# A change to a kernel

A Trainium2 kernel in Tile. Each change is traced through the code before it is run; then its result is given, and at the end why.

## The inputs

From the reference program:

~~~python
D_MODEL = 1024
BATCH = 1
SEQ = 512
DEPTH = 1
DN_HEADS = 4
DN_HEAD_DIM = 128
DN_WIDTH = DN_HEADS * DN_HEAD_DIM
CONV_WIDTH = 4
CHUNK = 64
SWA_HEADS = 8
SWA_KV_HEADS = 2
SWA_GROUP = SWA_HEADS // SWA_KV_HEADS
SWA_HEAD_DIM = 64
SWA_WIDTH = SWA_HEADS * SWA_HEAD_DIM
SWA_KV_WIDTH = SWA_KV_HEADS * SWA_HEAD_DIM
WINDOW = 128
MIX_WIDTH = DN_WIDTH + SWA_WIDTH
IN_SIZES = (3 * DN_WIDTH, DN_WIDTH, DN_HEADS, DN_HEADS, SWA_WIDTH, SWA_KV_WIDTH, SWA_KV_WIDTH)
IN_COLS = sum(IN_SIZES)
N_EXPERTS = 32
TOP_K = 4
D_FF = D_MODEL
SWIGLU_ALPHA = 1.702
SWIGLU_LIMIT = 7.0
MOE_BLOCK = 128
EPS = 1e-6
NEG = -1e30
DEPTH_2 = 2
GRID_W = 64
CTX_LEN = 256
Q_BLOCK = 128
ROPE_BASE = 10000.0
NEG_INF = -1e30
MLA_HEADS = 8
MLA_NOPE = 64
MLA_ROPE = 32
MLA_V = 64
MLA_Q_RANK = 256
MLA_KV_RANK = 256
GQA_HEADS = 8
GQA_KV_HEADS = 2
GQA_DIM = 64
WIN_HEADS = 8
WIN_KV_HEADS = 2
WIN_DIM = 64
CONV_CH = 512
CONV_K = 3
AB_MIX = MLA_HEADS * MLA_V + GQA_HEADS * GQA_DIM
AB_IN = sum(AB_SPLIT)
def setup_inputs(seed=0):
    out = dict(first_inputs(seed))
    for name, value in second_inputs(seed + 1).items():
        if name != "x":
            out[name + "_2"] = value
    return out
def setup_inputs(seed=0):
    import zlib
    import numpy as np
    out = dict(_drawn_inputs(seed))
    spreads = {}
    factors = {'norm1_w': 3.921,
     'dn_norm_w': 4.838,
     'q_norm_w': 8.0,
     'k_norm_w': 8.0,
     'sinks': 120.196,
     'b_router': 3.209,
     'b_up': 23.116,
     'b_down': 28.417,
     'mla_cq_gain_2': 8.0,
     'mla_ckv_gain_2': 3.037,
     'mla_q_gain_2': 8.0,
     'mla_k_gain_2': 8.0,
     'gqa_q_gain_2': 8.0,
     'gqa_k_gain_2': 8.0,
     'win_q_gain_2': 8.0,
     'win_k_gain_2': 8.0,
     'win_sink_2': 8.0,
     'norm2_w': 3.029}
    for name, (base, spread) in spreads.items():
        noise = np.random.default_rng([zlib.crc32(name.encode()), seed]).standard_normal(out[name].shape)
        drawn = base * np.exp(spread * noise) if base else spread * noise
        out[name] = jnp.asarray(drawn.astype(out[name].dtype))
    for name, factor in factors.items():
        out[name] = (out[name] * factor).astype(out[name].dtype)
    return out
~~~

## The kernel

This version passes the check below. Parts that the changes do not touch are left out, as marked.

~~~python
import math
from contextlib import ExitStack
import numpy as np
import concourse.bass as bass
import concourse.tile as tile
from concourse import mybir
from concourse.bass import ds
from concourse.masks import make_identity
F32 = mybir.dt.float32
F32R = mybir.dt.float32r
BF16 = mybir.dt.bfloat16
I32 = mybir.dt.int32
AF = mybir.ActivationFunctionType
OP = mybir.AluOpType
# ... lines 15 to 17 left out
P = 128
D = 1024
S = 512
NT = S // P
KT = D // P
# ... lines 23 to 26 left out
class Net:
# ... lines 28 to 33 left out
    def pool(self, name, bufs, side=None):
        return self.tc.tile_pool(name=name, bufs=bufs, side=side, reuse_waits="tile")
    def psum(self, name, bufs, side=None):
# ... lines 37 to 47 left out
    def rstd_pow(self, out, ss, scale, eps):
        nc = self.nc
        nc.gpsimd.tensor_scalar(out, ss, scale, eps, op0=OP.mult, op1=OP.add)
        nc.gpsimd.tensor_tensor(out, out, self.mhalf[: out.shape[0], : out.shape[1]], OP.pow)
    def split(self, hi, lo, src, eng=None):
        self.nc.scalar.activation(hi, src, AF.Copy)
        (eng or self.nc.vector).tensor_sub(lo, src, r32(hi))
    def wload(self, pool, src, kt, n, tag="raw"):
        raw = pool.tile([P, kt, n], F32, tag=tag, name="raw")
        self.nc.sync.dma_start(raw, src.rearrange("(k p) c -> p k c", p=P))
        return raw
    def wsplit(self, pool, raw, kt, n, eng=None):
        hi = pool.tile([P, kt, n], F32R, tag="whi", name="whi")
        lo = pool.tile([P, kt, n], F32R, tag="wlo", name="wlo")
        self.split(hi, lo, raw.rearrange("p (k c) -> p k c", k=kt) if len(raw.shape) == 2 else raw, eng)
        return hi, lo
    def mm3(self, ps, a, b, start, stop):
        nc = self.nc
        nc.tensor.matmul(ps, a[0], b[0], start=start, stop=False)
        nc.tensor.matmul(ps, a[0], b[1], start=False, stop=False)
        nc.tensor.matmul(ps, a[1], b[0], start=False, stop=stop)
    def setup(self):
        nc, c, A = self.nc, self.consts, self.A
        rows = c.tile([P, P], F32, name="vrows")
        q = nc.scalar
        q.dma_start(rows[0:8, :], A["c"].rearrange("o (r p) -> (o r) p", p=P))
        q.dma_start(rows[8:16, :], A["c_2"].rearrange("o (r p) -> (o r) p", p=P))
        q.dma_start(rows[16:24, :], A["c_ctx_2"].rearrange("(r p) -> r p", p=P))
        q.dma_start(rows[24:72, :], A["conv_w"].rearrange("l t (b p) -> (l t b) p", p=P))
        q.dma_start(rows[72:84, :], A["conv_w_2"].rearrange("l t (b p) -> (l t b) p", p=P))
        q.dma_start(rows[84:85, :], A["dn_norm_w"])
        q.dma_start(rows[85:93, :], A["norm1_w"].rearrange("o (r p) -> (o r) p", p=P))
        q.dma_start(rows[93:109, :], A["b_ada"][0:1, 0 : 2 * D].rearrange("o (r p) -> (o r) p", p=P))
        self.ident = c.tile([P, P], F32, name="ident")
        make_identity(nc, self.ident)
# ... lines 83 to 86 left out
        with self.tc.tile_pool(name="pset", bufs=1, space=PSUM, reuse_waits="tile") as ps:
            pt = ps.tile([P, P], F32, name="pt")
            nc.tensor.transpose(pt[:, :109], rows[:109, :], self.ident[:109, :109])
# ... lines 90 to 99 left out
    def ada_acc(self, pool, raws, c0, bufs=None, rest=None):
        nc, A = self.nc, self.A
        acc = pool.tile([P, 512], F32, tag="adaacc", name="adaacc", bufs=bufs)
        for half in range(2):
            raw = self.wload(raws, A["w_ada"][0, half * 512 : (half + 1) * 512, c0 : c0 + 512], 4, 512)
            for k in range(4):
                kk = half * 4 + k
                c = self.cs[:, kk : kk + 1]
                if kk == 0:
                    nc.vector.tensor_scalar(acc, raw[:, k, :], c, None, op0=OP.mult)
                elif kk < 6 or rest is None:
                    nc.vector.scalar_tensor_tensor(acc, raw[:, k, :], c, acc, op0=OP.mult, op1=OP.add)
                else:
                    if kk == 6:
                        rp = rest.tile([1, 512], F32, tag="cl", name="rp")
                    nc.tensor.matmul(rp, c, raw[:, k, :], start=kk == 6, stop=kk == 7)
# ... lines 116 to 120 left out
    def mixer(self, keep, x1, modd):
        tc, nc, A = self.tc, self.nc, self.A
        kp = keep.enter_context(self.pool("keepA", 1, side="right"))
        hTh = kp.tile([P, KT, S], F32R, tag="hTh", name="hTh")
        hTl = kp.tile([P, KT, S], F32R, tag="hTl", name="hTl")
        with ExitStack() as ctx:
# ... lines 127 to 131 left out
            with ExitStack() as c2:
                acc_p = c2.enter_context(self.psum("psA", 3))
                tp_p = c2.enter_context(self.psum("psT", 3))
                cl_p = c2.enter_context(self.psum("psL", 2))
                raws = c2.enter_context(self.pool("rawA", 4))
                wp = c2.enter_context(self.pool("wA", 2))
                with self.pool("h1", 2) as hp:
                    self.adaln1(hp, raws, tp_p, cl_p, hTh, hTl)
# ... lines 140 to 143 left out
                for c0, n in ((2048, 264), (2312, 256), (2568, 256)):
                    raw = self.wload(raws, w_in[:, c0 : c0 + n], KT, n)
                    w = self.wsplit(wp, raw, KT, n, eng=nc.gpsimd)
                    for t in range(NT):
                        ps = acc_p.tile([P, 512], F32, tag="acc", name="ps")
                        tt = slice(t * P, (t + 1) * P)
                        for k in range(KT):
                            self.mm3(ps[:, :n], (hTh[:, k, tt], hTl[:, k, tt]), (w[0][:, k, :], w[1][:, k, :]),
                                     k == 0, k == KT - 1)
                        nc.scalar.activation(SW[:, t, c0 - 2048 : c0 - 2048 + n], ps[:, :n], AF.Copy)
                rest = self.ada_rest(cv, raws, cl_p, modd)
                for u in (2, 3, 0, 1, 4, 5, 6, 7):
                    raw = self.wload(raws, w_in[:, u * 256 : (u + 1) * 256], KT, 256)
                    w = self.wsplit(wp, raw, KT, 256, eng=nc.gpsimd)
                    for b in range(2):
                        blk = 2 * u + b
                        bs = slice(b * P, (b + 1) * P)
                        ps = acc_p.tile([P, 512], F32, tag="acc", name="ps")
                        for k in range(KT):
                            self.mm3(ps, (w[0][:, k, bs], w[1][:, k, bs]), (hTh[:, k, :], hTl[:, k, :]),
                                     k == 0, k == KT - 1)
                        if blk < 12:
                            self.conv_silu(cv, tp_p, ps, blk, QKV, dn["ss"])
# ... lines 167 to 172 left out
            mT = [kp.tile([P, KT, S], F32R, tag=n, name="m" + n[1:]) for n in ("hTh", "hTl")]
            late, early = ExitStack(), ExitStack()
            M = {"raw": late.enter_context(self.pool("rawM", 2, side="right")),
                 "s": late.enter_context(self.pool("m2", 1, side="right")),
                 "ps": late.enter_context(self.psum("psM", 1, side="right"))}
            with ExitStack() as c2:
# ... lines 179 to 191 left out
                O = self.out_fetch(early, A["w_out"][0], "right")
                xp = early.enter_context(self.pool("xO", 1, side="right"))
                xs = []
                for t in range(NT):
                    xt = xp.tile([P, D], F32, name=f"xo{t}")
                    nc.sync.dma_start(xt, A["x"][0, t * P : (t + 1) * P, :])
                    xs.append(xt)
                for o in "hcgd":
                    for _ in gens[o]:
                        pass
                self.mods2(M, modd, 0)
        def mix(put):
            self.out_proj(O, xs, *mT, modd, x1, put)
            early.close()
        def fill():
            self.mods2(M, modd, 1)
            late.close()
            keep.close()
        return mix, fill
    def adaln1(self, hp, raws, tp_p, cl_p, hTh, hTl):
        nc, A = self.nc, self.A
        ss = hp.tile([P, NT], F32, name="ss", bufs=1)
        xs = []
        for t in range(NT):
            xt = hp.tile([P, D], F32, tag="xt", name="xt", bufs=4)
            nc.scalar.dma_start(xt, A["x"][0, t * P : (t + 1) * P, :])
            scr = hp.tile([P, D], F32, tag="scr", name="scr", bufs=1)
            nc.scalar.activation(scr, xt, AF.Square, accum_out=ss[:, t : t + 1])
            xs.append(xt)
        rstd = hp.tile([P, NT], F32, name="rstd", bufs=1)
        xT = hp.tile([P, KT, S], F32, name="xT", bufs=1)
        for t in range(NT):
            self.rstd_pow(rstd[:, t : t + 1], ss[:, t : t + 1], 1.0 / D, EPS)
            dg = hp.tile([P, P], F32, tag="dg", name="dg")
            nc.vector.tensor_scalar(dg, self.ident, rstd[:, t : t + 1], None, op0=OP.mult)
            for j in range(2):
                tp = tp_p.tile([P, 4, P], F32, tag="tp", name="tp")
# ... lines 229 to 234 left out
        def modulate(j):
            jj = slice(4 * j, 4 * j + 4)
            for row in (1, 0):
                acc = accs[j, row]
                cl = cl_p.tile([P, 512], F32, tag="cl", name="cl")
                for i in range(4):
                    ii = slice(i * P, (i + 1) * P)
# ... lines 242 to 250 left out
            for k in range(4 * j, 4 * j + 4):
                a, b = ab[:, 0, k : k + 1], ab[:, 1, k : k + 1]
                nc.scalar.activation(hTh[:, k, :], xT[:, k, :], AF.Identity, scale=a, bias=b)
                nc.vector.tensor_scalar(xT[:, k, :], xT[:, k, :], a, b, op0=OP.mult, op1=OP.add)
                nc.vector.tensor_sub(hTl[:, k, :], xT[:, k, :], r32(hTh[:, k, :]))
# ... lines 256 to 258 left out
    def ada_rest(self, hp, raws, ps_p, modd):
        nc, A = self.nc, self.A
        for i, row in enumerate((2, 4, 3, 5)):
            for j in range(2):
# ... lines 263 to 269 left out
                nc.sync.dma_start(modd[12 + i : 13 + i, j * 512 : (j + 1) * 512], mb)
                yield
    def to_channels(self, tp_p, ht, hTh, hTl, t):
        nc = self.nc
        for j in range(KT // 4):
            tp = tp_p.tile([P, 4, P], F32, tag="tp", name="tp")
            for i in range(4):
                k = 4 * j + i
                nc.tensor.transpose(tp[:, i, :], ht[:, k * P : (k + 1) * P], self.ident)
            hi = hTh[:, 4 * j : 4 * j + 4, t * P : (t + 1) * P]
            nc.scalar.activation(hi, tp, AF.Copy)
            nc.vector.tensor_sub(hTl[:, 4 * j : 4 * j + 4, t * P : (t + 1) * P], tp, r32(hi))
    def conv_silu(self, cv, tp_p, ps, blk, QKV, ss):
# ... lines 283 to 294 left out
        tp = tp_p.tile([P, NT, P], F32, tag="tp", name="tp")
        for t in range(NT):
            nc.tensor.transpose(tp[:, t, :], y[:, t * P : (t + 1) * P], self.ident)
# ... lines 298 to 302 left out
    def swa_consts(self, c1):
# ... lines 304 to 314 left out
        for h in range(8):
            nc.gpsimd.tensor_scalar(sl[:, h, :], self.ident, 2.0 ** (-(h + 1)), None, op0=OP.mult)
        identb = c1.tile([P, P], BF16, name="identb")
        nc.gpsimd.tensor_copy(identb, self.ident)
# ... lines 319 to 326 left out
    def swa(self, ctx, SC, SW, mTh, mTl):
# ... lines 328 to 344 left out
        W = {
            "identb": identb, "npt": 256, "nq": 4, "batch": 2, "serial": True, "st": c1,
# ... lines 347 to 349 left out
            "tp": lambda: s_p.tile([P, 4, P], F32, tag="s", name="tp"),
# ... lines 351 to 356 left out
        tp = W["tp"]()
        for t in range(NT):
            nc.tensor.transpose(tp[:, t, :], SW[:, t, 520:648], self.ident)
        self.k_stacks(tp, KH, KL, slice(0, S))
        def unit(t):
# ... lines 362 to 364 left out
            tt = slice(t * P, (t + 1) * P)
            def prep():
                u["q"] = c1.tile([P, 4, 2, P], F32R, tag="QS", name="QS")
                tp = W["tp"]()
                for j in range(4):
                    nc.tensor.transpose(tp[:, j, :], SW[:, t, 8 + 128 * j : 136 + 128 * j], self.ident)
                self.q_stacks(tp, u["q"])
            def qk(sp, g, b):
                h = 4 * g + b
                q = u["q"][:, h // 2, h % 2, :]
                keys = slice((t + 1) * P - n, (t + 1) * P)
# ... lines 376 to 385 left out
            def done(g, acc, f):
# ... lines 387 to 390 left out
                kt = 4 + 2 * g
                self.split(mTh[:, kt : kt + 2, tt], mTl[:, kt : kt + 2, tt], f2)
# ... lines 393 to 441 left out
    def dn_gates(self, sp, c1, ps_p, SW, dn):
        nc, A = self.nc, self.A
        H = 4
        sh = [P, NT, H]
# ... lines 446 to 450 left out
        xx = c1.tile(sh, F32, name="xx", bufs=1)
        nc.vector.tensor_add(xx, SW[:, :, 0:4], ab[:, 1:2, :].to_broadcast(sh))
        beta = sp.tile(sh, F32, name="beta")
        nc.scalar.activation(beta, SW[:, :, 4:8], AF.Tanh, scale=0.5)
        nc.vector.tensor_scalar(beta, beta, 1.0, 0.5, op0=OP.add, op1=OP.mult)
        e = c1.tile(sh, F32, name="e", bufs=1)
# ... lines 457 to 459 left out
        s = c1.tile(sh, F32, name="s", bufs=1)
# ... lines 461 to 495 left out
    def deltanet(self, ctx, dn, QKV, ZS, mTh, mTl):
        nc = self.nc
        H = 4
# ... lines 499 to 515 left out
        def turn(src):
            tp = ps("tp")
            for h in range(H):
                nc.tensor.transpose(tp[:, h, :], src[:, h, :], self.ident)
            return tp
        def prelude(t):
# ... lines 522 to 544 left out
            kk = ps("kk")
# ... lines 546 to 572 left out
            rp = ps("kk")
# ... lines 574 to 589 left out
        def solve(u):
            up, wp = ps("kk"), ps("gb")
# ... lines 592 to 597 left out
        def chunks(u):
# ... lines 599 to 628 left out
            tt = slice(t * P, (t + 1) * P)
# ... lines 630 to 662 left out
    def moe(self, mix, fill, x1, modd, h2d, Yd, beside=(), after=None):
        tc, nc, A = self.tc, self.nc, self.A
        NE = self.NE
        with ExitStack() as ctx:
# ... lines 667 to 687 left out
            with c2:
# ... lines 689 to 718 left out
                def turn(blocks, i):
                    nat = self.NAT[blocks[0][0]]
                    return [(cap, idx, self.tokens(pools, xg, cap, nat, tags[i][n]))
                            for n, (cap, idx, xg) in enumerate(blocks)]
                cur, ahead = turn(prep(order[0]), 0), prep(order[1])
                down, beside = None, iter(beside)
                def step():
# ... lines 726 to 770 left out
    def route(self, c1, mix, modd, h2d):
# ... lines 772 to 794 left out
        with ExitStack() as ctx:
            hp = ctx.enter_context(self.pool("h2", 2))
            acc_p = ctx.enter_context(self.psum("psR", 2))
            tp_p = ctx.enter_context(self.psum("psRT", 2))
# ... lines 799 to 801 left out
            nw = hp.tile([P, D], F32, tag="ht", name="nw")
# ... lines 803 to 822 left out
            def put(t, xt):
                ht = hp.tile([P, D], F32, tag="ht", name="ht")
                nc.scalar.activation(ht, xt, AF.Square, accum_out=ss[:, t : t + 1])
                self.rstd_pow(rstd[:, t : t + 1], ss[:, t : t + 1], 1.0 / D, EPS)
                ht = hp.tile([P, D], F32, tag="ht", name="ht")
# ... lines 828 to 832 left out
                    tp = tp_p.tile([P, 4, P], F32, tag="tp", name="tp")
# ... lines 834 to 914 left out
        ip = pools["tp"].tile([P, 512], F32, tag="tp", name="ip")
# ... lines 916 to 972 left out
            tp = pools["tp"].tile([P, 512], F32, tag="tp", name="tp")
# ... lines 974 to 979 left out
    def expert_mm(self, raws, pools, tab, blocks, pick, src, c0, b0):
# ... lines 981 to 992 left out
        for q in range(4):
            raw = raws.tile([P, 2, D], F32, tag="raw", name="raw")
            nc.sync.dma_start(raw, src[q * 256 : (q + 1) * 256, c0 : c0 + D].rearrange("(k p) c -> p k c", p=P))
            for k in range(2):
                kk = 2 * q + k
# ... lines 998 to 1043 left out
                tp = pools["tp"].tile([P, 4, P], F32, tag="tp", name="tp")
# ... lines 1045 to 1056 left out
        py = self.expert_mm(raws, pools, tab, blocks, pick, w_dn, 0, 2 * D)
# ... lines 1058 to 1140 left out
    def combine(self, cp, x1, Yd, g2, t):
        nc = self.nc
        rows = Yd[4 * t * P : 4 * (t + 1) * P, :].rearrange("(p k) d -> p k d", k=4)
        ys = []
        for i in range(4):
            ys.append(cp.tile([P, D], F32, tag="y4", name="y4", bufs=6))
            nc.sync.dma_start(ys[i], rows[:, i, :])
        xt = cp.tile([P, D], F32, tag="xt", name="xt")
# ... lines 1149 to 1160 left out
    def mods2(self, M, modd, i):
        nc, A = self.nc, self.A
        for j in range(6):
            cc = slice(j * 512, (j + 1) * 512)
            mb = M["s"].tile([2, 512], F32, tag="mb", name="mb")
            nc.sync.dma_start(mb, A["mod_b_2"][i : i + 1, cc].to_broadcast([2, 512]))
            ps = M["ps"].tile([2, 512], F32, tag="mps", name="mps")
            for half in range(2):
                raw = self.wload(M["raw"], A["mod_w_2"][i, half * 512 : (half + 1) * 512, cc], 4, 512)
                for k in range(4):
                    kk = 4 * half + k
                    nc.tensor.matmul(ps, self.cs[:, 8 + kk : 17 + kk : 8], raw[:, k, :], start=(kk == 0),
                                     stop=(kk == KT - 1))
            nc.vector.tensor_add(mb, ps, mb)
            nc.sync.dma_start(modd[6 * i + j // 2 : 6 * i + j // 2 + 4 : 3, (j % 2) * 512 : (j % 2) * 512 + 512], mb)
    def proj_tok(self, raws, wp, acc_p, w, cols, hTh, hTl, nt, put):
        for c0, n in cols:
            raw = self.wload(raws, w[:, c0 : c0 + n], KT, n)
            ws = self.wsplit(wp, raw, KT, n)
            for t in range(nt):
                tt = slice(t * P, (t + 1) * P)
# ... lines 1182 to 1186 left out
    def proj_ch(self, raws, wp, acc_p, w, c0, hTh, hTl, nt, put):
        raw = self.wload(raws, w[:, c0 : c0 + 256], KT, 256)
        ws = self.wsplit(wp, raw, KT, 256)
# ... lines 1190 to 1197 left out
    def context(self, modd, kv):
# ... lines 1199 to 1201 left out
        with ExitStack() as ctx:
# ... lines 1203 to 1220 left out
                    raw = W["raw"].tile([P, 1024], F32, tag="raw", name="raw")
# ... lines 1222 to 1224 left out
            def weights(W):
                raw, sz, m = W["next"]
                fetch(W)
                hi = W["w"].tile([P, 1024], F32R, tag="whi", name="whi")[:, :sz]
                lo = W["w"].tile([P, 1024], F32R, tag="wlo", name="wlo")[:, :sz]
# ... lines 1230 to 1234 left out
            def rows(W, kt, m, x, put, k0=0):
                accs = [W["acc"].tile([P, 512], F32, tag="acc", name="acc")[:, :m] for _ in range(2)]
                kc = min(kt, 4 if m <= 256 else 2)
                for q in range(0, kt, kc):
                    yield
                    hi, lo = weights(W)
                    for k in range(kc):
                        for t in range(2):
                            tt = slice(t * P, (t + 1) * P)
# ... lines 1244 to 1247 left out
            def adaln(W, load, row, sc, sh, x):
# ... lines 1249 to 1251 left out
                for t in range(2):
                    xt = load(t)
                    st = np_.tile([P, 2], F32, tag="ast", name="ast", bufs=2)
                    ht = flat("s4")
                    nc.scalar.activation(ht, xt, AF.Square, accum_out=st[:, 0:1])
                    self.rstd_pow(st[:, 1:2], st[:, 0:1], 1.0 / D, EPS)
                    ht = flat("s4")
# ... lines 1259 to 1286 left out
            sc, sh = flat("s0"), flat("s1")
            def load(t):
                xt = flat(f"s{2 + t}")
# ... lines 1290 to 1300 left out
            for u in range(4):
                accs = [W["acc"].tile([P, 512], F32, tag="acc", name="acc")[:, :n] for _ in range(2)]
                for q in (0, 4):
                    yield
                    hi, lo = weights(W)
# ... lines 1306 to 1315 left out
            st = np_.tile([P, 2, 4], F32, name="cst")
            for c in range(2):
                def put_c(ps, t, c=c):
# ... lines 1319 to 1321 left out
                    CC = np_.tile([P, 256], F32, tag="CC", name="CC")
                    nc.vector.scalar_tensor_tensor(CC, ps, st[:, t, 2 + c : 3 + c], cg[:, c * 256 : c * 256 + 256],
                                                   op0=OP.mult, op1=OP.mult)
                    tp = W["tp"].tile([P, 4, P], F32, tag="tp", name="tp")
                    for k in range(2):
                        nc.tensor.transpose(tp[:, k, :], CC[:, k * P : (k + 1) * P], self.ident)
                    tt = slice(t * P, (t + 1) * P)
# ... lines 1329 to 1377 left out
                "tp": lambda: tp.tile([P, 4, P], F32, tag="tp", name="tp"),
# ... lines 1379 to 1415 left out
            def mla(j):
# ... lines 1417 to 1430 left out
                def qk(sp, i, t):
                    tt = slice(i * 512 + t * P, i * 512 + (t + 1) * P)
                    kk = slice(i * 512 + 2 * P, i * 512 + 4 * P)
                    hi, lo = u["kq"]
                    self.mm3(sp[:, :n], (hi[:, tt], lo[:, tt]), (hi[:, kk], lo[:, kk]), True, True)
                    return sp[:, :n]
                def times(x, eng=nc.vector):
                    eng.tensor_mul(GT[0][:, j, :], x[:, 0:2].rearrange("p a b -> p (a b)"), GT[0][:, j, :])
# ... lines 1439 to 1447 left out
            for i in range(2):
                self.split(mT[0][:, 4 * i : 4 * i + 4, :], mT[1][:, 4 * i : 4 * i + 4, :], GT[i])
            xc = []
            for t in range(2):
                x = flat(f"s{2 + t}")
                nc.sync.dma_start(x, cx[t * P : (t + 1) * P, :])
                xc.append(x)
            gr = flat("s0")
            nc.scalar.dma_start(gr, modd[5:6, :].to_broadcast([P, D]))
            for c in range(4):
                def put_o(ps, t, c=c):
                    cc = slice(c * 256, c * 256 + 256)
# ... lines 1460 to 1462 left out
                yield from rows(W, KT, 256, mT, put_o)
# ... lines 1464 to 1470 left out
            yield from rows(W, KT, 256, hT, put_k)
# ... lines 1472 to 1520 left out
    def attend_steps(self, W, units):
# ... lines 1522 to 1525 left out
        for n, u in enumerate(units):
            s1, s3 = [], []
            if u is not None:
                u["pt"] = {}
                u["st"] = W["st"].tile([P, 3, 2 * W["nq"]], F32, tag="st", name="st", bufs=3)
# ... lines 1531 to 1556 left out
    def att_scores(self, W, u, i, b, m=1):
# ... lines 1558 to 1562 left out
        nm = u["st"][:, 0, c : c + m]
# ... lines 1564 to 1567 left out
        for x in range(m):
            pt = W["pt"].tile([P, W["npt"]], F32, tag="pt", name="pt")
            nc.scalar.activation(pt[:, :n], s[x], AF.Exp, bias=nm[:, x : x + 1],
                                 accum_out=u["st"][:, 1, c + x : c + x + 1])
            u["pt"][i, b + x] = pt
    def att_sums(self, W, u):
        nc = self.nc
        n = 2 * W["nq"]
        den, es = u["st"][:, 1, :], u["st"][:, 2, :]
        if "sink" in u:
            nc.vector.tensor_add(es, u["sink"][:, 0, :], u["st"][:, 0, :])
# ... lines 1579 to 1581 left out
        d3 = W["st"].tile([P, 3, n], BF16, tag="d3", name="d3", bufs=2)
# ... lines 1583 to 1594 left out
    def att_values(self, W, u, i, k):
        nc = self.nc
        nq = W["nq"]
        if k == 0:
            u["acc"] = W["acc"]()[:, : nq * P]
            if i == 0:
                u["o"] = W["st"].tile([P, nq, P], F32, tag="fold", name="fold", bufs=1)
        last = u["nk"] - 1
        tp = W["tp"]()
        for b in range(nq):
            nc.tensor.transpose(tp[:, b, :], u["pt"][i, b][:, k * P : (k + 1) * P], self.ident)
        h = W["PT"].tile([P, nq * P], F32R, tag="PTh", name="PTh")
        l = W["PT"].tile([P, nq * P], F32R, tag="PTl", name="PTl")
        self.split(h, l, tp[:, :nq, :].rearrange("p a b -> p (a b)"))
# ... lines 1609 to 1626 left out
    def att_pools(self, ctx, npt):
        c1 = ctx.enter_context(self.pool("ati", 1, side="right"))
        identb = c1.tile([P, P], BF16, name="identb")
        self.nc.vector.tensor_copy(identb, self.ident)
        sp = ctx.enter_context(self.psum("psAS", 2))
        tp = ctx.enter_context(self.psum("psAT", 3))
        acc = ctx.enter_context(self.psum("psAA", 1))
        return {
# ... lines 1635 to 1639 left out
            "st": c1,
            "sp": lambda: sp.tile([P, 1024], F32, tag="sp", name="sp"),
            "tp": lambda: tp.tile([P, 4, P], F32, tag="tp", name="tp"),
            "acc": lambda: acc.tile([P, 512], F32, tag="att", name="att"),
        }
    def out_fetch(self, ctx, w_out, side=None):
        O = {"raw": ctx.enter_context(self.pool("rawO", 4, side=side)), "src": w_out}
        O["first"] = self.out_raws(O, 0)
        return O
    def out_start(self, ctx, O, side=None, eng=None):
        O["w"] = ctx.enter_context(self.pool("wO", 4, side=side))
        O["ws"] = [self.wsplit(O["w"], raw, 2, 512, eng) for raw in O["first"]]
# ... lines 1652 to 1655 left out
    def out_rows(self, O, acc_p, yp, mT, gr, xs, put):
        nc = self.nc
        for j in range(2):
            cc = slice(j * 512, (j + 1) * 512)
            ws = [self.wsplit(O["w"], raw, 2, 512) for raw in self.out_raws(O, 1)] if j else O["ws"]
            for t in range(NT):
                tt = slice(t * P, (t + 1) * P)
                ps = acc_p.tile([P, 512], F32, tag="acc", name="ps")
                for k in range(KT):
                    hi, lo = ws[k // 2]
                    self.mm3(ps, (mT[0][:, k, tt], mT[1][:, k, tt]), (hi[:, k % 2, :], lo[:, k % 2, :]), k == 0, k == KT - 1)
# ... lines 1667 to 1671 left out
    def gate_row(self, pool, modd, row, scale, name):
        nc = self.nc
        gr = pool.tile([P, D], F32, name=name)
        nc.scalar.dma_start(gr, modd[row : row + 1, :].to_broadcast([P, D]))
        if scale != 1.0:
            nc.gpsimd.tensor_scalar_mul(gr, gr, scale)
        return gr
    def adaln_rows(self, hp, modd, row):
        nc = self.nc
        sc = hp.tile([P, D], F32, name="scr_", tag="arow0", bufs=1)
        nc.scalar.dma_start(sc, modd[row + 1 : row + 2, :].to_broadcast([P, D]))
        nc.vector.tensor_scalar_add(sc, sc, 1.0)
        sh = hp.tile([P, D], F32, name="shr_", tag="arow1", bufs=1)
        nc.scalar.dma_start(sh, modd[row : row + 1, :].to_broadcast([P, D]))
        return sc, sh
    def adaln_tile(self, hp, tp_p, xt, rows, hTh, hTl, t):
        nc = self.nc
        sc, sh = rows
        ht = hp.tile([P, D], F32, tag="ht", name="ht")
        st = hp.tile([P, 2], F32, tag="st", name="st")
        nc.scalar.activation(ht, xt, AF.Square, accum_out=st[:, 0:1])
        self.rstd_pow(st[:, 1:2], st[:, 0:1], 1.0 / D, EPS)
        ht = hp.tile([P, D], F32, tag="ht", name="ht")
        nc.vector.scalar_tensor_tensor(ht, xt, st[:, 1:2], sc, op0=OP.mult, op1=OP.mult)
        nc.vector.tensor_add(ht, ht, sh)
        self.to_channels(tp_p, ht, hTh, hTl, t)
    def second_start(self, pre, modd):
        nc, A = self.nc, self.A
        ctx = pre["ctx"] = ExitStack()
        c1 = ctx.enter_context(self.pool("abc", 1, side="right"))
        pre["cg"] = c1.tile([P, 512], F32, name="cg")
        nc.scalar.dma_start(pre["cg"][:, 0:256], A["mla_cq_gain_2"].to_broadcast([P, 256]))
        nc.scalar.dma_start(pre["cg"][:, 256:512], A["mla_ckv_gain_2"].to_broadcast([P, 256]))
        pre["rows"] = self.adaln_rows(c1, modd, 0)
        pre["g2"] = c1.tile([P, D], F32, name="g2")
        nc.scalar.dma_start(pre["g2"], modd[15:16, :].to_broadcast([P, D]))
        rgs = [[c1.tile([P, NT, d], F32, name=f"rg{i}{x}") for x, d in (("a", 64 if i < 2 else 96), ("b", 64 if i < 2 else 32))]
               for i in range(4)]
        with self.pool("ab5", 1, side="right") as cp:
            rp = cp.tile([P, NT, 192], F32, name="rp")
            nc.scalar.dma_start(rp, A["rope"].rearrange("(t p) c -> p t c", p=P))
            gains = [self.gain_row(cp, A[n], s, f"gn{i}") for i, (n, s) in enumerate(
# ... lines 1714 to 1719 left out
    def first_weights(self, pre, i):
        c0, n = self.GCOLS[i]
        raw = self.wload(pre["raw"], self.A["ab_w_in_2"][0][:, c0 : c0 + n], KT, n)
        return raw
    GCOLS = ((512, 272), (784, 272), (1056, 256))
    def second(self, pre, x1, modd, Yd, x2, kv, out):
        tc, nc, A = self.tc, self.nc, self.A
        with ExitStack() as xr:
            cdr = ExitStack()
            with ExitStack() as ab:
                X3, Q, hT, raws = self.layer_ab(pre, ab, xr, cdr, x1, modd, Yd, x2, kv)
            self.layer_cd(cdr, X3, Q, hT, raws, modd, kv, out)
    def layer_ab(self, pre, ab, xr, cdr, x1, modd, Yd, x2, kv):
# ... lines 1733 to 1740 left out
        with ExitStack() as c2:
            c2.enter_context(pre["ctx"])
            raws, wp = pre["raw"], pre["w"]
            acc_p = c2.enter_context(self.psum("psD", 4))
            tp_p = c2.enter_context(self.psum("psDT", 3))
            h1 = c2.enter_context(self.pool("ab2", 1, side="right"))
            hTh = h1.tile([P, KT, S], F32R, name="hTh")
            hTl = h1.tile([P, KT, S], F32R, name="hTl")
            st = h1.tile([P, NT, 4], F32, name="st")
            cg, rg, rows = pre["cg"], pre["rg"], pre["rows"]
# ... lines 1751 to 1771 left out
                if b > 544:
                    s_ = max(a, 544)
                    nc.scalar.activation(gkv[:, t, s_ - 544 : b - 544], ps[:, s_ - a :], AF.Copy)
                if b == 800:
                    norm([(gqr[:, t, 32:544], 8, 64, rg[0]), (gkv[:, t, 0:128], 2, 64, rg[1])], t)
            with ExitStack() as c3:
                hp = c3.enter_context(self.pool("ab3", 2))
                cp = c3.enter_context(self.pool("cmb", 2))
                w3 = c3.enter_context(self.pool("wD3", 1))
                ws = []
                for t in range(NT):
                    xt = self.combine(cp, x1, Yd, pre["g2"], t)
                    if t == 0:
                        pre["first"].append(self.first_weights(pre, 2))
                        ws = [self.wsplit(wp if i < 2 else w3, raw, KT, self.GCOLS[i][1], eng=None)
                              for i, raw in enumerate(pre["first"])]
                    nc.scalar.dma_start(x2[t * P : (t + 1) * P, :], xt)
                    self.adaln_tile(hp, tp_p, xt, rows, hTh, hTl, t)
                    tt = slice(t * P, (t + 1) * P)
                    for (c0, n), w in zip(self.GCOLS, ws):
                        ps = acc_p.tile([P, 512], F32, tag="acc", name="ps")
                        for k in range(KT):
                            self.mm3(ps[:, :n], (hTh[:, k, tt], hTl[:, k, tt]), (w[0][:, k, :], w[1][:, k, :]),
                                     k == 0, k == KT - 1)
                        put_g(ps[:, :n], c0, n, t)
            qp = mid.enter_context(self.pool("abQ", 1))
            qa = qp.tile([P, NT, 8, 96], F32, name="qa")
            ka = qp.tile([P, NT, 8, 96], F32, name="ka")
            va = qp.tile([P, NT, 512], F32, name="va")
            cp = c2.enter_context(self.pool("ab4", 1))
            cTh = cp.tile([P, 4, S], F32R, name="cTh")
            cTl = cp.tile([P, 4, S], F32R, name="cTl")
            def put_c(ps, c0, n_, t):
                i = c0 // 256
                scr = cp.tile([P, 256], F32, tag="scr", name="scr")
                nc.scalar.activation(scr, ps, AF.Square, accum_out=st[:, t, i : i + 1])
                self.rstd_pow(st[:, t, 2 + i : 3 + i], st[:, t, i : i + 1], 1.0 / 256, EPS)
                CC = cp.tile([P, 256], F32, tag="CC", name="CC", bufs=2)
                nc.vector.scalar_tensor_tensor(CC, ps, st[:, t, 2 + i : 3 + i], cg[:, c0 : c0 + n_], op0=OP.mult,
                                               op1=OP.mult)
                tp = tp_p.tile([P, 4, P], F32, tag="tp", name="tp")
                for k in range(2):
                    nc.tensor.transpose(tp[:, k, :], CC[:, k * P : (k + 1) * P], self.ident)
                tt = slice(t * P, (t + 1) * P)
                self.split(cTh[:, 2 * i : 2 * i + 2, tt], cTl[:, 2 * i : 2 * i + 2, tt], tp[:, 0:2, :])
            self.proj_tok(raws, wp, acc_p, w_in, [(0, 256), (256, 256)], hTh, hTl, NT, put_c)
            for w, kt0, cols, nc_ in ((A["mla_w_uq_2"][0], 0, 768, 384), (A["mla_w_ukv_2"][0], 2, 1024, 512)):
                raw = self.wload(raws, w, 2, cols)
                ws = self.wsplit(wp, raw, 2, cols)
                for t in range(NT):
                    tt = slice(t * P, (t + 1) * P)
                    for j in range(2):
                        cc = slice(j * nc_, (j + 1) * nc_)
                        ps = acc_p.tile([P, 512], F32, tag="acc", name="ps")
                        for k in range(2):
                            self.mm3(ps[:, :nc_], (cTh[:, kt0 + k, tt], cTl[:, kt0 + k, tt]),
                                     (ws[0][:, k, cc], ws[1][:, k, cc]), k == 0, k == 1)
                        if kt0 == 0:
                            nc.scalar.activation(qa[:, t, 4 * j : 4 * j + 4, :].rearrange("p h d -> p (h d)"),
                                                 ps[:, :384], AF.Copy)
                        else:
# ... lines 1833 to 1841 left out
            for u in range(4):
# ... lines 1843 to 1846 left out
                self.proj_ch(raws, wp, acc_p, w_in, 1312 + 256 * u, hTh, hTl, NT, put_gate)
        nb = ((0, 512), (512, 256))
        with ExitStack() as c2:
# ... lines 1850 to 1858 left out
            sh = {}
            def mla(j):
                u = {"nk": nk}
                def prep():
                    u["t"] = []
                    for i in range(2):
                        h = 2 * j + i
                        hi = mw.tile([96, 10 * P], F32R, tag="kqh", name="kqh", bufs=4)
                        lo = mw.tile([96, 10 * P], F32R, tag="kql", name="kql", bufs=4)
                        src = [qa[:, t, h, :] for t in range(NT)] + [kac[:, t, h, :] for t in range(2)] + [
                            ka[:, t, h, :] for t in range(NT)]
                        for t0 in (0, 4, 8):
                            tn = min(4, 10 - t0)
                            tq = W["tp"]()
                            for t in range(tn):
                                nc.tensor.transpose(tq[:96, t, :], src[t0 + t], self.ident)
                            cc = slice(t0 * P, (t0 + tn) * P)
                            self.split(hi[:, cc], lo[:, cc], tq[:96, :tn, :].rearrange("p a b -> p (a b)"))
                        u["t"].append((hi, lo))
# ... lines 1878 to 1882 left out
                def qk(sp, i, t):
                    tt = slice(t * P, (t + 1) * P)
                    hi, lo = u["t"][i]
                    for a, m in nb:
                        ks = slice(512 + a, 512 + a + m)
                        self.mm3(sp[:, a : a + m], (hi[:, tt], lo[:, tt]), (hi[:, ks], lo[:, ks]), True, True)
                    return sp[:, : nk * P]
                def times(x, eng=nc.vector):
                    eng.tensor_mul(GT[:, j, :], x.rearrange("p a b -> p (a b)"), GT[:, j, :])
                u.update(prep=prep, qk=qk, v=lambda i, k: u["V"][:, k, i, :], scale=times, done=self.gate_done(times))
                return u
            def share():
                gkc = sh["gkc"] = gw.tile([P, 2, 256], F32, name="gkc")
                nc.scalar.dma_start(gkc, kv["gkv"].rearrange("(t p) d -> p t d", p=P))
                KH = sh["KH"] = gw.tile([P, 2, nk * P], F32R, name="KH")
                KL = sh["KL"] = gw.tile([P, 2, nk * P], F32R, name="KL")
                for src, t0, tn in ((gkc, 0, 2), (gkv, 2, 4)):
                    tq = W["tp"]()
                    for t in range(tn):
                        nc.tensor.transpose(tq[:, t, :], src[:, t, 0:128], self.ident)
                    self.k_stacks(tq, KH, KL, slice(t0 * P, (t0 + tn) * P))
            def switch():
                mid.close()
                sh["O"] = self.out_start(ab, self.out_fetch(ab, A["ab_w_out_2"][0]), eng=nc.gpsimd)
                mp = ab.enter_context(self.pool("abM", 1))
                sh["mT"] = [mp.tile([P, KT, S], F32R, name=f"mT{i}") for i in range(2)]
            def gqa(j):
                u = {"nk": nk}
                g = j // 2
                def prep():
                    if j == 0:
                        V2 = sh["V2"] = vp.tile([P, nk, 2, P], F32R, tag="V", name="V2")
                        self.v_parts(V2[:, 0:2], sh["gkc"][:, :, 128:256])
# ... lines 1916 to 1919 left out
                    for t in range(NT):
                        nc.tensor.transpose(tq[:, t, :], gqr[:, t, 32 + j * P : 32 + (j + 1) * P], self.ident)
# ... lines 1922 to 1926 left out
                def qk(sp, i, t):
                    KH, KL = sh["KH"], sh["KL"]
# ... lines 1929 to 1932 left out
                def times(x, eng=nc.vector):
                    eng.tensor_mul(GT[:, 4 + j, :], x.rearrange("p a b -> p (a b)"), GT[:, 4 + j, :])
                def last(x, eng):
                    eng = nc.vector if j == 3 else eng
                    times(x, eng)
                    for k in (j, 4 + j):
                        nc.scalar.activation(sh["mT"][0][:, k, :], GT[:, k, :], AF.Copy)
                        eng.tensor_sub(sh["mT"][1][:, k, :], GT[:, k, :], r32(sh["mT"][0][:, k, :]))
                u.update(prep=prep, qk=qk, v=lambda i, k: sh["V2"][:, k, g, :], scale=times, done=self.gate_done(last))
# ... lines 1942 to 1952 left out
        with ExitStack() as c2:
            hp = c2.enter_context(self.pool("cd3", 2, side="right"))
            yp = c2.enter_context(self.pool("cry", 1, side="right"))
            tp_p = c2.enter_context(self.psum("psCT", 2))
            acc_p = c2.enter_context(self.psum("psCO", 3))
            rows = self.adaln_rows(hp, modd, 6)
            gr = self.gate_row(yp, modd, 2, 0.5, "gr")
            raw = self.wload(raws, A["cd_w_in_2"][0][:, 0:256], KT, 256)
            self.out_rows(sh["O"], acc_p, yp, sh["mT"], gr, X3,
                          lambda t: self.adaln_tile(hp, tp_p, X3[t], rows, *hT, t))
            wh, wl = [[sh["O"]["raw"].tile([P, 4, 256], F32R, tag="raw", name="w0") for _ in range(2)] for _ in range(2)]
            for i in range(2):
                self.split(wh[i], wl[i], raw[:, 4 * i : 4 * i + 4, :])
            for t in range(NT):
                tt = slice(t * P, (t + 1) * P)
                ps = acc_p.tile([P, 512], F32, tag="acc", name="ps")
                for k in range(KT):
                    self.mm3(ps[:, :256], (hT[0][:, k, tt], hT[1][:, k, tt]), (wh[k // 4][:, k % 4, :], wl[k // 4][:, k % 4, :]),
# ... lines 1971 to 1973 left out
    def layer_cd(self, cdr, X3, Q, hT, raws, modd, kv, out):
# ... lines 1975 to 1977 left out
        hTh, hTl = hT
        with ExitStack() as cd:
# ... lines 1980 to 1994 left out
            nc.gpsimd.tensor_copy(identb, self.ident)
# ... lines 1996 to 2003 left out
            def unit(t):
# ... lines 2005 to 2008 left out
                def prep(W=W):
                    u["q"] = g1.tile([P, 4, 2, P], F32R, tag="QS", name="QS", bufs=2)
                    tq = W["tp"]()
                    for j in range(4):
                        nc.tensor.transpose(tq[:, j, :], Q[:, t, j * P : (j + 1) * P], self.ident)
                    self.q_stacks(tq, u["q"])
                def qk(sp, g, b):
# ... lines 2016 to 2019 left out
                    keys = slice((2 + a) * P, (2 + b_) * P)
# ... lines 2021 to 2032 left out
                def done(g, acc, f):
# ... lines 2034 to 2036 left out
                    tt = slice(t * P, (t + 1) * P)
                    gt = GT[:, 2 * g : 2 * g + 2, tt]
                    eng = nc.gpsimd if t < NT - 1 else nc.vector
                    eng.tensor_mul(gt, f2, gt)
                    if g:
                        self.split(mTh[:, 0:4, tt], mTl[:, 0:4, tt], GT[:, :, tt], eng)
                u.update(prep=prep, qk=qk, scale=scale, done=done, v=lambda g, k: V2[:, tiles[k], g, :], sink=sink)
                return u
            with ExitStack() as c2:
                c2.enter_context(cdr)
                acc_p = c2.enter_context(self.psum("psF", 4))
                wp = c2.enter_context(self.pool("wF", 2, side="right"))
                cp = c2.enter_context(self.pool("cd2", 1, side="right"))
                np_ = c2.enter_context(self.pool("cd8", 2, side="right"))
                rp = cp.tile([P, NT, 192], F32, name="rp")
                nc.scalar.dma_start(rp, A["rope"].rearrange("(t p) c -> p t c", p=P))
                gains = [self.gain_row(cp, A[n], s, f"gn{i}") for i, (n, s) in enumerate(
                    (("win_q_gain_2", 0.125), ("win_k_gain_2", 1.0)))]
                rg = [self.rope_gains([cp.tile([P, NT, 64], F32, name=f"rg{i}{x}") for x in "ab"], g, rp[:, :, 0:64],
# ... lines 2056 to 2069 left out
                self.proj_tok(raws, wp, acc_p, w_in, [(256, 256), (512, 256)], hTh, hTl, NT, put_qkv)
# ... lines 2071 to 2074 left out
                for u in range(2):
# ... lines 2076 to 2093 left out
                    def put_g(ps, b):
# ... lines 2095 to 2097 left out
                        kt = 4 + 2 * u + b
# ... lines 2099 to 2101 left out
                W["tp"] = lambda: acc_p.tile([P, 512], F32, tag="acc", name="tp").rearrange("p (a b) -> p a b", b=P)
# ... lines 2103 to 2114 left out
            O = self.out_start(cd, self.out_fetch(cd, A["cd_w_out_2"][0], "right"), "right", nc.gpsimd)
# ... lines 2116 to 2131 left out
        out.append(np.concatenate([np.concatenate([np.cos(a), np.cos(a)], 1) for a in ang], 1))
        out.append(np.concatenate([np.concatenate([-np.sin(a), np.sin(a)], 1) for a in ang], 1))
    return np.concatenate(out, 1).astype(np.float32)
def body(tc, A, out):
    nc = tc.nc
    with ExitStack() as ctx:
        consts = ctx.enter_context(tc.tile_pool(name="consts", bufs=1, reuse_waits="tile"))
        dp = ctx.enter_context(tc.tile_pool(name="dram", bufs=1, space=DRAM))
# ... lines 2140 to 2143 left out
        modd = dp.tile([16, D], F32, name="modd")
# ... lines 2145 to 2158 left out
def kernel(**inputs):
# ... lines 2160 to 2171 left out
    for i, (shape, dtype) in enumerate(_OUTS):
        dt = _mybir.dt.from_np(_np.dtype(dtype))
        outs.append(nc.dram_tensor(f"out_{i}_dram", shape, dt, kind="ExternalOutput").ap())
# ... lines 2175 to 2178 left out
~~~

## The check

Each version is built for the chip and then run in the instruction-level simulator with its race detector on. The run must end, and the outputs must be finite and agree with the reference within bounds. A version can fail by a data race, a semaphore race, a deadlock, NaN or inf, wrong values, a read of memory that it has not written, or a refusal by the build. The simulator fills memory that was never written with NaN and refuses most reads of bytes that still belong to an earlier tile. Tile gives a tile its slot at its first write; tiles of one tag take their slots in the order in which the code first writes them, while other ready work may be reordered; a deadlock over slots is found when the kernel is built. The race detector takes semaphore waits and drains, with what follows from them, as order. Queue order serves between TensorE's matmuls and transposes, except in the row-tile case below; on another engine it does not order a compute instruction's write after an earlier compute instruction's read, whatever the distance. It also counts as data races, when nothing orders them, two engines on one PSUM bank and 32-partition quadrant, reads included; two matmuls from different row tiles of one tiling mode into one bank and quadrant; and two Pool instructions in which different Q7 cores both read or both write the same 16 partitions, the cores being counted from each operand's start partition. A wait on an engine's compute instruction covers its earlier compute instructions. Most reads of SBUF or PSUM bytes last written under another tensor's name are refused, padding included.

## Change 1, to the kernel above

~~~diff
--- before.py
+++ after.py
@@ -204,7 +204,6 @@
             self.out_proj(O, xs, *mT, modd, x1, put)
             early.close()
         def fill():
-            self.mods2(M, modd, 1)
             late.close()
             keep.close()
         return mix, fill
~~~

### Trace

1. The diff has one hunk. In `fill()` the call `self.mods2(M, modd, 1)` is removed; `late.close()` and `keep.close()` stay. The call touched the pools in `M` (`rawM`, `m2` tag `mb`, PSUM `psM` tag `mps`), the input `mod_w_2[1]`, `mod_b_2[1]`, and rows of the DRAM tile `modd`.

2. Which rows did the call write? The store is `modd[6 * i + j // 2 : 6 * i + j // 2 + 4 : 3, ...]`. With i = 1, j = 0: rows 6 and 9, columns 0:512. j = 1: rows 6 and 9, columns 512:1024. j = 2, 3: slice 7:11:3, rows 7 and 10. j = 4, 5: slice 8:12:3, rows 8 and 11. Together they cover rows 6 to 11 in full. With i = 0, the call kept in `mixer`, the rows are 0 and 3, 1 and 4, 2 and 5, so rows 0 to 5.

3. Does another printed line write rows 6 to 11? `modd = dp.tile([16, D], F32, name="modd")` has 16 rows. `ada_rest` stores `modd[12 + i : 13 + i, ...]` for i = 0..3: rows 12 to 15. `mods2` with i = 0 gives rows 0 to 5. The tally 6 + 6 + 4 = 16 matches the tile's rows exactly, so the removed call was the writer that completes it. No other store into `modd` is printed. Lines 2145 to 2158 of `body` are left out; they hold the calls around it, and a second `mods2` there would need `M`, which is local to `mixer` and whose pools `late.close()` shuts. No printed return exposes it: `return mix, fill`.

4. Who reads rows 6 to 11? In `layer_ab`'s last block, `rows = self.adaln_rows(hp, modd, 6)`. That helper does `nc.scalar.dma_start(sc, modd[row + 1 : row + 2, :].to_broadcast([P, D]))`, row 7, and then `modd[row : row + 1, :]`, row 6. Both are DMA reads of DRAM that step 3 leaves unwritten. The two transfers are unconditional and happen once in each run. `layer_cd` receives `modd` as well, and its gate would presumably use row 8, but those lines are left out and are not needed.

5. Could the read sit on an unused path? `sc` goes through `nc.vector.tensor_scalar_add(sc, sc, 1.0)`, and the result enters `adaln_tile` by `scalar_tensor_tensor(ht, xt, st[:, 1:2], sc, ...)` for each t, then `tensor_add(ht, ht, sh)`. `to_channels` carries `ht` into `hT`, which the next matmuls consume through `self.mm3(ps[:, :256], (hT[0][:, k, tt], ...`. The values therefore feed the output.

6. Would the build stop first? Does Tile need a writer for a tile that is read? `modd` as a whole is written: rows 12 to 15 and 0 to 5 precede. The read of rows 6 and 7 has an allocated tile to address. The read has no producer overlapping its rows, so it merely gets no wait on a write; nothing printed makes that a wait for ever. A builder check for partly written tiles is not visible in the code.

7. Does the missing work break a slot chain? `rawM` (bufs 2), `m2` (bufs 1) and `psM` (bufs 1) are all used by the kept `self.mods2(M, modd, 0)` and then closed by `late.close()`. With i = 1 absent, six `mb` first writes, six `mps` and twelve `raw` vanish; each remaining occupant has its readers (`tensor_add(mb, ps, mb)`, the store of `mb`, the matmuls on `raw`). Releases come earlier, never later. The question of a deadlock closes here. Space does not grow.

8. Does removal create a race? Tile derives its waits from the remaining accesses. The later occupants of the closed pools wait on the i = 0 accessors instead of the i = 1 ones. No manual semaphore hung on the removed instructions in the printed lines, so this closes.

9. How does the fault show itself? The simulator fills never-written memory with NaN, and rows 6 and 7 are never written within this kernel. Two appearances compete: a refusal of the read as unwritten, or NaN flowing into `sc`. The check lists "a read of memory that it has not written" as a failure, and the bytes are read by a DMA, ahead of any arithmetic. The refusal described concerns bytes of an earlier tile; for plain unwritten memory the stated mechanism is the NaN fill. With one DRAM pool `dram`, bufs 1, no printed line shows `modd` reusing an earlier tile's bytes. Either way the first offending event is the DMA that loads row 7; the NaN in `sc` follows from it.

10. Weighing: the unwritten read is certain on every schedule, and no race, deadlock or space fault competes. The forecast is a read of never-written memory at `adaln_rows(hp, modd, 6)`; the nearest alternative is that it is reported only as the NaN it delivers.

Verdict before the run: it reads memory that it has not written, or goes out of bounds (chance of passing: 2 in 100).

### Result

The version produced NaN or inf.

~~~text
NonfiniteError: modd_94 has 131072 nan elements, 100%
~~~

## Trying a fix

Steps 3, 4 and 9 found this: `modd_94` is the tile `modd`, and 131072 = 128 x 1024 elements, 100% NaN, is one unwritten row broadcast by `adaln_rows`. A repair must write rows 6 to 11 before `late.close()`; beside the kept `mods2` call `M` is open.

~~~diff
--- before.py
+++ after.py
@@ -201,4 +201,5 @@
                         pass
                 self.mods2(M, modd, 0)
+                self.mods2(M, modd, 1)
         def mix(put):
             self.out_proj(O, xs, *mT, modd, x1, put)
~~~

The second call writes rows 6 to 11 in full, ahead of every read of them, and `fill()` stays without it. It reuses the slots of `rawM`, `m2` and `psM`, so no space is added; each `raw`, `mb` and `mps` is released by its own matmuls, add or store. The new risk is a wait cycle from the earlier place, against the pools still open in `mixer`, but the call takes tiles only from `M`, so this weighs little. Chance of passing: 93 in 100.

The patched version passed the check.

The run confirms that writing rows 6 to 11 from `mixer` cures the fault; it did not run on a chip. The call's late place in `fill()` is given up. Two points go too far: "broadcast by `adaln_rows`", since the message names no helper and left-out lines of `context` may load such a row, and "must write rows 6 to 11 before `late.close()`", which holds only with `M`'s pools. "Ahead of every read" rests on left-out lines of `body`.

## Why change 1 failed

The check fills never-written memory with NaN, and Tile orders a read only after writes that the code contains. Before the change, the call in `fill()` supplied the rows while the pools of `M` were still open.

A chip would be harmed too: the code never computes the second layer's scale and shift, so whatever those DRAM bytes held would modulate the tokens.

The trace in hindsight. The cause was right, but the forecast class was not: the trace ranked the failure as a refused unwritten read, and the check reported NaN. Steps 2 and 3 decided the cause, with step 4's reads of rows 7 and 6; the patched version bears it out.

Step 10 names the fault rightly but is false in its ranking: the check gave NaN, which it had put second. Step 9 had already noted the NaN fill as "the stated mechanism" for plain unwritten memory.

The result settles step 6's doubt: the build did not refuse the version. Step 3 rested in part on the left-out lines 2145 to 2158, and step 4's row 8 use in `layer_cd` was a guess. Step 3 also goes too far in "would need `M`, which is local to `mixer`": `mods2` takes its pools as a parameter, so other code could pass pools of its own. Step 9's "the first offending event is the DMA that loads row 7" is not shown either: the left-out lines of `context` may load one of rows 6 to 11 earlier. The trace named no second fault, and the passing run showed none.

To carry over. When a change removes a call that fills rows of a shared DRAM tile, work out which rows its slice covers and look for a remaining reader of them. Under this check such a read of plain never-written DRAM came out as NaN at the load, with the broadcast size as the count.
